# A change to a kernel

A Trainium2 kernel in Tile. Each change is traced through the code before it is run; then its result is given, and at the end why.

## The inputs

From the reference program:

~~~python
D_MODEL = 1024
BATCH = 1
SEQ = 512
DEPTH = 1
CHUNK = 64
QBLK = 128
N_MIXERS = 4
N_MEM = 256
ATT_HEADS = 16
ATT_HD = D_MODEL // ATT_HEADS
ML_HEADS = 4
ML_DK = D_MODEL // 2 // ML_HEADS
ML_DV = D_MODEL // ML_HEADS
GLA_HEADS = 4
GLA_DK = D_MODEL // 2 // GLA_HEADS
GLA_DV = D_MODEL // GLA_HEADS
GLA_RANK = 16
GLA_TAU = 16.0
XA_HEADS = 4
XA_HD = D_MODEL // XA_HEADS
D_FF = 2816
CONV_W = 3
DN_ALPHA = (2.0 * DEPTH) ** 0.25
DN_BETA = (8.0 * DEPTH) ** -0.25
LN_EPS = 1e-5
RMS_EPS = 1e-6
FOX_F_BIAS = 2.0
ML_F_BIAS = 3.0
SB_IN = 3 * D_MODEL
FOX_IN = 3 * D_MODEL + ATT_HEADS
ML_WIDTHS = [ML_HEADS * ML_DK, ML_HEADS * ML_DK, ML_HEADS * ML_DV, ML_HEADS * ML_DV, ML_HEADS, ML_HEADS]
GLA_WIDTHS = [GLA_HEADS * GLA_DK, GLA_HEADS * GLA_DK, GLA_HEADS * GLA_DV, GLA_HEADS * GLA_DV, GLA_RANK]
F32 = jnp.float32
DEPTH_2 = 2
N_A = DEPTH_2 // 2
N_B = DEPTH_2 - N_A
EPS = 1e-6
D_FF_2 = ((8 * D_MODEL + 3 * 256 - 1) // (3 * 256)) * 256
SSM_EXPAND = 2
CONV_W_2 = 4
def setup_inputs(seed=0):
    out = dict(first_inputs(seed))
    for name, value in second_inputs(seed + 1).items():
        if name != "x":
            out[name + "_2"] = value
    return out
def setup_inputs(seed=0):
    import zlib
    import numpy as np
    out = dict(_drawn_inputs(seed))
    spreads = {}
    factors = {'ffn_conv_b': 3.667, 'cmp_pos_k_2': 7.18}
    for name, (base, spread) in spreads.items():
        noise = np.random.default_rng([zlib.crc32(name.encode()), seed]).standard_normal(out[name].shape)
        drawn = base * np.exp(spread * noise) if base else spread * noise
        out[name] = __import__('jax').numpy.asarray(drawn.astype(out[name].dtype))
    for name, factor in factors.items():
        out[name] = (out[name] * factor).astype(out[name].dtype)
    return out
~~~

## The kernel

This version passes the check below. Parts that the changes do not touch are left out, as marked.

~~~python
import math
from contextlib import ExitStack
import numpy as np
import concourse.bass as bass
import concourse.tile as tile
from concourse import mybir
from concourse.masks import make_identity
from concourse._compat import with_exitstack
F32 = mybir.dt.float32
FR = mybir.dt.float32r
BF = mybir.dt.bfloat16
AF = mybir.ActivationFunctionType
ALU = mybir.AluOpType
AX = mybir.AxisListType
P = 128
T = 512
D = 1024
NT = 4
NK = 8
# ... lines 20 to 25 left out
NRAW, NWH = 4, 6
# ... lines 27 to 29 left out
COLS = {}
def _col_layout():
    at = 0
    for name, n in (("ln_g", 24), ("ln_b", 24), ("ffn_conv", 132), ("ffn_conv_b", 44),
                    ("npre_mix", 16), ("npre_ffn", 16), ("npost_mix", 16), ("npost_ffn", 16),
                    ("kv_norm", 8), ("mod_b", 96), ("kv_mod_b", 16), ("c", 8),
                    ("ssm_conv", 96), ("ssm_conv_b", 24), ("ssm_norm", 16), ("ssm_d", 16)):
        COLS[name] = (at, n)
        at += n
    return at
NCOLS = _col_layout()
class Stream:
    def __init__(self, nc, pool, plan, raw_bufs, hl_bufs, ahead):
        self.nc, self.pool, self.plan = nc, pool, plan
        self.rb, self.hb, self.ahead = raw_bufs, hl_bufs, ahead
        self.at = 0
        self.n_dma = 0
        self.n_split = 0
        self.raw = {}
        self.hl = {}
# ... lines 50 to 56 stand in the diff
        w = self.plan[i][2]
        t = self.raw.pop(i)
        h = self.pool.tile([P, 1024], FR, name=f"wh{i}", tag="wh", bufs=self.hb)
        l = self.pool.tile([P, 1024], FR, name=f"wl{i}", tag="wl", bufs=self.hb)
        self.nc.scalar.copy(h[:, :w], t[:, :w])
        self.nc.vector.tensor_sub(l[:, :w], t[:, :w], h[:, :w].bitcast(F32))
        self.hl[i] = (h, l)
    def fill(self, upto):
        upto = min(upto, len(self.plan) - 1)
        while self.n_split <= upto:
            while self.n_dma <= self.n_split:
                self._dma(self.n_dma)
                self.n_dma += 1
            self._split(self.n_split)
            self.n_split += 1
    def group(self, names, aheads):
        at = self.at
        return [self.take(n, a, at) for n, a in zip(names, aheads)]
    def take(self, name, ahead=None, oldest=None):
        i = self.at
        assert self.plan[i][0] == name, (self.plan[i][0], name)
        self.fill(i + (self.ahead if ahead is None else ahead))
        self.at += 1
        oldest = i if oldest is None else oldest
        while self.n_dma < min(self.n_split + self.rb, len(self.plan)):
# ... lines 82 to 85 left out
        return self.hl.pop(i)
def run_gens(*gens):
    live = [[g, float(next(g)), 0.0] for g in gens]
    stuck = set()
    while live:
# ... lines 91 to 93 left out
        try:
            c = next(e[0])
# ... lines 96 to 108 left out
def kernel_body(ctx: ExitStack, tc: tile.TileContext, ins, out, dbg=None):
    nc = tc.nc
    dbg = dbg or {}
    mm = nc.tensor.matmul
    V, S, G = nc.vector, nc.scalar, nc.gpsimd
    cp = ctx.enter_context(tc.tile_pool(name="cp", bufs=1))
    wp = ctx.enter_context(tc.tile_pool(name="wp", bufs=1))
    bp = ctx.enter_context(tc.tile_pool(name="bp", bufs=1))
    sp = ctx.enter_context(tc.tile_pool(name="sp", bufs=4))
    pp = ctx.enter_context(tc.tile_pool(name="pp", bufs=8, space=bass.MemoryType.PSUM))
# ... lines 119 to 124 left out
    def gt(shape=(P, 1024), dt=F32, name="g"):
        return bp.tile(list(shape), dt, name=nm(name), tag="g", bufs=NG)
    def st(shape=(P, 512), dt=F32, name="s"):
        return bp.tile(list(shape), dt, name=nm(name), tag="s", bufs=NS)
    def bank(name="b"):
        return pp.tile([P, 512], F32, name=nm(name), tag="b", bufs=8)
    def small(w, name, bufs=3):
        return sp.tile([P, w], F32, name=nm(name), tag=name, bufs=bufs)
    def xt_pair():
        h = bp.tile([P, NK, T], FR, name=nm("xTh"), tag="xTh", bufs=1)
        l = bp.tile([P, NK, T], FR, name=nm("xTl"), tag="xTl", bufs=1)
        return h, l
    def f(ap):
        return ap.bitcast(F32)
# ... lines 139 to 143 left out
    G.memset(sbmask, 0.0)
    G.affine_select(out=sbmask, in_=sbmask, compare_op=ALU.is_gt, fill=NEG, base=0,
                    pattern=[[-1, P]], channel_multiplier=1)
    mhalf = cp.tile([P, 1], F32, name="mhalf")
    G.memset(mhalf, -0.5)
    onesr = cp.tile([P, P], FR, name="onesr")
    onesf = onesr.bitcast(F32)
    one = st((P, P), name="one")
    G.memset(one, 1.0)
# ... lines 153 to 158 left out
    G.memset(cmaskb, 0.0)
    G.affine_select(out=cmaskb, in_=cmaskb, compare_op=ALU.is_ge, fill=NEG, base=0,
# ... lines 161 to 164 left out
        at = COLS[name][0] + i
# ... lines 166 to 177 left out
    def plan_ffn(up, down, tag):
        u, d = add(tag + "u", up), add(tag + "d", down)
        j0 = 0
        for n in FFN_GROUPS:
            for j in range(j0, j0 + n):
                plan.extend([u[j], u[NFF + j]])
            for h in range(2):
                plan.extend(d[h * 11 + j0 // 2: h * 11 + (j0 + n) // 2])
# ... lines 186 to 197 left out
    plan += add("nsao", "w_nsao")
    plan_ffn("w_f3u", "w_f3d", "f3")
    ws = Stream(nc, wp, plan, NRAW, NWH, 2)
    def mm3(o, lh, ll, rh, rl, start, stop):
        mm(o, lh, rl, start=start, stop=False)
        mm(o, lh, rh, start=False, stop=False)
        mm(o, ll, rh, start=False, stop=stop)
    def split(psrc, h, l, scale=None):
        if scale is None:
            S.copy(h, psrc)
            V.tensor_sub(l, psrc, f(h))
        else:
            S.mul(h, psrc, scale)
            V.scalar_tensor_tensor(l, psrc, scale, f(h), ALU.mult, ALU.subtract)
    def ws_unit(b, u, x, c0, c1):
        h, l = u
        for k in range(NK):
            sl = slice(k * P, (k + 1) * P)
            mm3(b[:, c0:c1], h[:, sl], l[:, sl], x[0][:, k, c0:c1], x[1][:, k, c0:c1],
                k == 0, k == NK - 1)
    def staggered(names, unit, evac, rest):
        us = ws.group(names, [0] * len(names))
        bs = [bank() for _ in us]
        rest = list(rest)
        for q in range(len(us) + 1):
            while rest and rest[0][0] <= q:
                rest.pop(0)[1]()
                if not rest:
                    ws.fill(ws.at + 1)
# ... lines 227 to 232 left out
    def ws_stage(name, n, x, evac, stag=0, tail=None):
        yield n * 5.2
        if stag:
            yield from staggered([name] * stag, [lambda u, b, c: ws_unit(b, u, x, *c)] * stag, evac, tail)
        for q in range(stag, n):
            u = ws.take(name)
# ... lines 239 to 242 left out
    def drive(gen):
        for _ in gen:
            pass
    def ts_mm(b, u, kk, kt, t, start, stop):
        h, l = u
        sl = slice(t * P, (t + 1) * P)
        mm3(b, kt[0][:, sl], kt[1][:, sl], h[:, kk * 512:(kk + 1) * 512],
# ... lines 250 to 256 left out
    def down(name, kts, half0, half1, stages=(), last=True):
        n = len(kts) // 2
        yield n * 10.4
        bs = [bank() for _ in range(NT)]
        for u in range(n):
            while kts[2 * u] is None or kts[2 * u + 1] is None:
                yield None
            w = ws.take(name)
            for t in range(NT):
                for kk in range(2):
                    ts_mm(bs[t], w, kk, kts[2 * u + kk], t, u == 0 and kk == 0, u == n - 1 and kk == 1)
# ... lines 268 to 271 left out
        for u in range(n - nl):
            w = ws.take(name)
            for t in range(NT):
                for kk in range(2):
                    ts_mm(bs[t], w, kk, kts[2 * u + kk], t, u == 0 and kk == 0, u == n - 1 and kk == 1)
# ... lines 277 to 280 left out
        if nl:
            wl = ws.group([name] * nl, [0] * (nl - 1) + [NWH - nl])
        for t in range(NT):
            if nl:
                for i, w in enumerate(wl):
                    u = n - nl + i
                    for kk in range(2):
                        ts_mm(bs[t], w, kk, kts[2 * u + kk], t, u == 0 and kk == 0, u == n - 1 and kk == 1)
# ... lines 289 to 294 left out
    def to_xT(src, t, x, ga, gb):
        sl = slice(t * P, (t + 1) * P)
        x32 = gt((P, NK, P), name="x32")
# ... lines 298 to 304 left out
        for q in range(2):
            ks = slice(4 * q, 4 * q + 4)
            S.copy(x[0][:, ks, sl], x32[:, ks, :])
            V.tensor_sub(x[1][:, ks, sl], x32[:, ks, :], f(x[0][:, ks, sl]))
    def rstd(var, eps, name="rs"):
# ... lines 310 to 312 left out
        G.tensor_tensor(r, ve, mhalf, ALU.pow)
        return r
    def rstd_sum(ss):
        ve = small(1, "ve")
        V.tensor_scalar(ve, ss, 1.0 / D, RMS_EPS, ALU.mult, ALU.add)
        r = small(1, "rs")
        G.tensor_tensor(r, ve, mhalf, ALU.pow)
        return r
    h = [None] * NT
    hsp = tc.dram_tile([T, D], F32, name="hsp")
    modc = cp.tile([P, 112], F32, name="modc")
    cs = cp.tile([P, 8], F32, name="cs")
    class Mods:
        def __init__(self):
# ... lines 327 to 329 left out
            self.raw, self.acc, self.pend = [], None, None
            self.limit, self.idle = 0, 0
        def _load(self, upto):
            while self.loaded < min(upto, len(self.order)):
                r = st(name="mraw")
                nc.scalar.dma_start(r, ins["w_mod"][self.order[self.loaded]])
                self.raw.append(r)
# ... lines 337 to 340 left out
        def _step(self):
# ... lines 342 to 352 left out
            r = self.raw.pop(0)
# ... lines 354 to 374 left out
        def _reduce(self, i, acc):
            b = bank()
            for q in range(4):
                mm(b[:, q:q + 1], acc[:, q * P:(q + 1) * P], onesf[:, 0:1], start=True, stop=True)
# ... lines 379 to 381 left out
    def diag_prep(cl, n):
        gh = sp.tile([P, n], FR, name=nm("gh"), tag="gh", bufs=2)
        gl = small(n, "gl", bufs=2)
# ... lines 385 to 387 left out
        for src in (f(gh), gl):
            d = st((P, n, P), FR, name="dg")
# ... lines 390 to 393 left out
    def diag_rows(ds):
        b = bank()
        for q, d in enumerate(ds):
            mm(b, onesr, d.rearrange("p a b -> p (a b)"), start=q == 0, stop=q == 1)
        return b
    def gate_row(gate, npost):
        name, idx = npost
        gc = small(8, "gc", bufs=2)
        V.tensor_mul(gc, modc[:, gate * 8:gate * 8 + 8], col(name, idx * 8, 8))
        gp = gt(name="gp")
        for hf in range(2):
            ds = diag_prep(gc[:, hf * 4:hf * 4 + 4], 4)
            yield gp
            S.copy(gp[:, hf * 512:(hf + 1) * 512], diag_rows(ds))
        yield gp
    rows = {}
    def row(key, i):
        t = gt(name="row")
# ... lines 412 to 416 left out
    def ln_half(t, b, hf):
        sl = slice(hf * 512, (hf + 1) * 512)
        V.scalar_tensor_tensor(h[t][:, sl], h[t][:, sl], ALPHA, b, ALU.mult, ALU.add)
        if hf == 0:
            stats[t] = small(12, "bst", bufs=5)
        V.bn_stats(stats[t][:, hf * 6:(hf + 1) * 6], h[t][:, sl])
    def ln_stat(t):
        mv = small(2, "mv")
        V.bn_aggr(mv, stats.pop(t))
        stats[t] = mv, rstd(mv[:, 1:2], LN_EPS)
    def ln_norm(t, cut=512):
        mv, r = stats.pop(t)
        xh = gt(name="xh")
# ... lines 430 to 436 left out
    for q in range(4):
        r = wp.tile([P, 1024], F32, name=f"xraw{q}", tag="raw", bufs=NRAW)
        nc.sync.dma_start(r, ins["xT"][:, 2 * q:2 * q + 2, :].rearrange("p k t -> p (k t)"))
        if q == 0:
            ws._dma(0)
            ws.n_dma = 1
        r3 = r.rearrange("p (k t) -> p k t", k=2)
        S.copy(x[0][:, 2 * q:2 * q + 2, :], r3)
        V.tensor_sub(x[1][:, 2 * q:2 * q + 2, :], r3, f(x[0][:, 2 * q:2 * q + 2, :]))
        if q == 0:
            ws._split(0)
            ws.n_split = 1
    vs = [gt(name="v") for _ in range(NT)]
    def v_proj():
        yield 8 * 5.2
        for hf in range(2):
            bs = [bank() for _ in range(NT)]
            for u in range(4):
                w = ws.take("sbv")
# ... lines 456 to 460 left out
            for t in range(NT):
                S.copy(vs[t][:, hf * 512:(hf + 1) * 512], bs[t])
# ... lines 463 to 467 left out
    def sb_dense(j):
        yield 10.4
        for which in range(2):
            w = ws.take("sbqk")
            b = bank()
            for k in range(NK):
                sl = slice(k * P, (k + 1) * P)
                mm3(b, w[0][:, sl], w[1][:, sl], x[0][:, k, :], x[1][:, k, :], k == 0, k == NK - 1)
                if k % 2:
                    yield 1.3
            o = gt((P, 2, T), FR, name="qk")
            split(b, o[:, 0, :], o[:, 1, :])
            qk[j, which] = o
    def sb_a(j):
        yield 2 * 2.2
        q, k = qk.pop((j, 0)), qk.pop((j, 1))
        for hh in range(2):
            r = slice(hh * 64, hh * 64 + 64)
            for gi, grp in enumerate(SB_GRP):
                b = bank()
                at = 0
                for i in grp:
# ... lines 490 to 492 left out
                    mm(o, q[r, 0, tl], k[r, 1, :w], start=True, stop=False)
                    mm(o, q[r, 0, tl], k[r, 0, :w], start=False, stop=False)
                    mm(o, q[r, 1, tl], k[r, 0, :w], start=False, stop=False)
                    mm(b[:, at + w - P:at + w], identb, sbmask, start=False, stop=True)
# ... lines 497 to 513 left out
    def sb_b(j):
        yield 2 * 3.5
        ob = bank()
        for hh in range(2):
            wt = {}
            for grp in ((0,), (1,), (2, 3)):
# ... lines 520 to 527 left out
                S.copy(o[:, :at], b[:, :at])
                at = 0
                for s in grp:
                    wt[s] = o[:, at:at + (NT - s) * P]
# ... lines 532 to 534 left out
            for s in range(NT):
                mm(ob[hh * 64:hh * 64 + 64, s * P:], vs[s][:, c:c + 64], wt[s],
                   start=s == 0, stop=s == NT - 1)
                yield 0.6
        for i in range(NT):
            sk.pop((j, 0, i)), sk.pop((j, 1, i))
        o = gt((P, 2, T), FR, name="att")
        split(ob, o[:, 0, :], o[:, 1, :])
# ... lines 543 to 547 left out
    def mem_dma(eng):
        for q in range(2):
            r = gt((P, 4, 256), name="memraw")
            eng.dma_start(r, ins["memT"][:, 4 * q:4 * q + 4, :])
            memraw.append(r)
    def mem_split():
        memT.clear()
        for r in memraw:
            mh, ml = gt((P, 4, 256), FR, name="mh"), gt((P, 4, 256), FR, name="ml")
            S.copy(mh, r)
# ... lines 558 to 560 left out
    def mem_k():
        yield 8 * 2.6
        for i in range(8):
            w = ws.take("mk")
            b = bank()
            for k in range(NK):
                sl = slice(k * P, (k + 1) * P)
                m = memT[k // 4]
                mm3(b[:, :256], w[0][:, sl], w[1][:, sl], m[0][:, k % 4, :], m[1][:, k % 4, :],
# ... lines 570 to 624 left out
    for it in range(10):
        ws.hook = (lambda i: mods.step(2)) if it < 8 else None
# ... lines 627 to 640 left out
        if it == 9:
            load_h(ins["x"])
            mixo, lst, tail = ln_stage("mixo", att, 0)
# ... lines 644 to 656 left out
    def xa_scores(hp):
# ... lines 658 to 665 left out
        for t in range(NT):
# ... lines 667 to 677 left out
            sm = small(2, "sm")
# ... lines 679 to 697 left out
        for hh in range(2):
# ... lines 699 to 726 left out
    xao, lst, tail = ln_stage("xao", att, 1)
# ... lines 728 to 736 left out
    ws.hook = lambda i: mods.step(2)
    def conv3(b, i):
        c = st(name="c3")
        S.activation(c, b, AF.Identity, bias=col("ffn_conv_b", i), scale=col("ffn_conv", 2 * 44 + i))
# ... lines 741 to 790 left out
        S.activation(xh[t], h[t], AF.Square, accum_out=ss)
# ... lines 792 to 813 left out
    def ada(sc, sh, gname, gidx):
        a = small(8, "adaA", bufs=3)
        V.scalar_tensor_tensor(a, modc[:, sc * 8:sc * 8 + 8], 1.0, col(gname, gidx * 8, 8), ALU.add, ALU.mult)
        return (lambda k: a[:, k:k + 1]), (lambda k: modc[:, sh * 8 + k:sh * 8 + k + 1])
    ws.hook = None
# ... lines 819 to 826 left out
    tail = tails(stages, 1, 4)
# ... lines 828 to 843 left out
        S.activation(xb[r], b[r], AF.Identity, bias=dtb[:, 0:1])
        S.activation(u[r], xb[r], AF.Abs)
        S.activation(u[r], u[r], AF.Exp, scale=-1.0)
# ... lines 847 to 886 left out
        S.activation(c, b, AF.Identity, bias=col("ssm_conv_b", i), scale=col("ssm_conv", 72 + i))
# ... lines 888 to 920 left out
    class Group:
# ... lines 922 to 1025 left out
        def N(self):
            rb = diag_rows(self.ds)
            for j in range(4):
                jj = 4 * self.g + j
                y = yst[jj // 2][:, j % 2, :]
                V.scalar_tensor_tensor(y, y, col("ssm_norm", jj), rb, ALU.mult, ALU.mult)
            xs.pop(2 * self.g), xs.pop(2 * self.g + 1)
    first = [("B", 0), ("dt", 0), ("C", 0), ("x", 0)]
    dtg = dt_steps()
    def first_evac(q, b):
        in_evac(*first[q], b)
        if q == 1:
            next(dtg)
            next(dtg)
    drive(staggered(["ssm" + k for k, _ in first],
                    [lambda u, b, c, m=32 if k == "dt" else P: in_unit(u, b, *c, m) for k, _ in first],
                    first_evac, tail))
    for i in range(1, 4):
        drive(in_dense([("x", i)]))
        if i < 3:
            next(dtg)
    kts = [None] * 16
    def keep(i):
# ... lines 1049 to 1051 left out
        else:
            o = gt((P, 2, T), FR, name="yT")
            hi, lo = o[:, 0, :], o[:, 1, :]
        S.copy(hi, y)
        V.tensor_sub(lo, y, f(hi))
        kts[i] = (hi, lo)
        if i % 2:
            yst.pop(i // 2)
# ... lines 1060 to 1065 left out
    def scan_steps(g):
        q = Gr[g]
        return [
            [q.P] + ([lambda: next(dtg)] if g == 0 else []),
# ... lines 1070 to 1079 left out
    def post_stage(name, kts, gp, ypart, ab, final=None, done=None):
        yg, s0, r1 = {}, {}, {}
        state = {"x": None}
        def half(t, b, hf):
            sl = slice(hf * 512, (hf + 1) * 512)
            if ypart is None:
                y, src = st(name="yg"), b
            else:
                y = src = ypart[t, hf]
                V.tensor_add(y, y, b)
            ss = small(1, "ss0", bufs=10)
            j = st(name="junk")
            S.activation(j, src, AF.Square, accum_out=ss)
            V.tensor_mul(y, src, gp[:, sl])
            yg[t, hf], s0[t, hf] = y, ss
        def half1(t, b):
            half(t, b, 1)
            ss = small(1, "ss")
            V.tensor_tensor(ss, s0.pop((t, 0)), s0.pop((t, 1)), ALU.add)
            r1[t] = rstd_sum(ss)
        def add(t):
            r = r1.pop(t)
            for hf in range(2):
                sl = slice(hf * 512, (hf + 1) * 512)
                V.scalar_tensor_tensor(h[t][:, sl], yg.pop((t, hf)), r, h[t][:, sl], ALU.mult, ALU.add)
            if final is None:
                rms_a(t)
            else:
                final(t)
        def scale(t):
            rms_c(t)
            if done is not None:
                done(t)
        def turn(t):
            if callable(ab):
                ab(t, xh.pop(t))
                return
            if state["x"] is None:
                state["x"] = xt_pair()
            to_xT(xh.pop(t), t, state["x"], *ab)
        stages = [(0, add)] if final else [(1, rms_b), (2, turn), (1, scale), (0, add)]
        return down(name, kts, lambda t, b: half(t, b, 0), half1, stages), state, tails(stages, 1, 4)
    gpg, gps = gate_row(2, ("npost_mix", 0)), []
    for g in range(4):
# ... lines 1124 to 1129 left out
        if g == 3:
            steps[0] += [lambda: next(gpg)]
            steps[1] += [lambda: next(gpg)]
            steps[2] += [lambda: gps.append(next(gpg))]
# ... lines 1134 to 1138 left out
    gen, pst, tail = post_stage("ssmo", kts, gps[0], None, ada(4, 3, "npre_ffn", 0))
    next(gen)
# ... lines 1141 to 1144 left out
    for u in range(6):
# ... lines 1146 to 1148 left out
        for _ in range(2):
            next(gen)
        for go in rest.pop(0):
            go()
    for go in rest.pop(0):
        go()
    mods.until(11)
    ws.hook = lambda i: mods.step(2)
    for i in range(12, 16):
        keep(i)
    for t in range(NT):
        h[t] = gt(name="h")
        G.dma_start(h[t], hsp[t * P:(t + 1) * P, :])
    drive(gen)
    x = pst["x"]
    kts = None
    if "xm0" in dbg:
        for _, go in tail:
# ... lines 1167 to 1170 left out
    def act2(j, which, b, held):
# ... lines 1172 to 1176 left out
        c = held.pop(0)
        V.tensor_mul(c, c, b)
        o = gt((P, 2, T), FR, name="pT")
        split(c, o[:, 0, :], o[:, 1, :])
        return (o[:, 0, :], o[:, 1, :])
    def ffn2(tag, gate, npost, tail, ab, final=None, done=None):
        yp = {}
        for gi, kk in ffn(tag, act2, tail):
            if gi == 2:
                break
            def part(t, b, hf, gi=gi):
                if gi == 0:
                    yp[t, hf] = st(name="yp")
                    S.copy(yp[t, hf], b)
# ... lines 1191 to 1193 left out
        for gp in gate_row(gate, npost):
            pass
        gen, pst, rest = post_stage(tag + "d", kk, gp, yp, ab, final, done)
        drive(gen)
        return pst["x"], rest
    xr = [None] * NT
    def to_raw(src, t):
        xr[t] = gt((P, NK, P), name="xr")
        for q in range(2):
# ... lines 1203 to 1206 left out
            S.copy(xr[t][:, 4 * q:4 * q + 4, :], b.rearrange("p (k t) -> p k t", k=4))
    def affine(t, dst, tmp, ga, gb):
        sl = slice(t * P, (t + 1) * P)
        for k in range(NK):
            if k % 4 < 2:
                S.activation(tmp[:, k, :], xr[t][:, k, :], AF.Identity, bias=gb(k), scale=ga(k))
            else:
                V.tensor_scalar(tmp[:, k, :], xr[t][:, k, :], ga(k), gb(k), ALU.mult, ALU.add)
            if k % 4 == 3:
                ks = slice(k - 3, k + 1)
                S.copy(dst[0][:, ks, sl], tmp[:, ks, :])
                V.tensor_sub(dst[1][:, ks, sl], tmp[:, ks, :], f(dst[0][:, ks, sl]))
    state = {"x": None}
    def kv_after(t, src):
        if state["x"] is None:
            state["x"] = xt_pair()
            state["ab"] = ada(13, 12, "kv_norm", 0)
        to_raw(src, t)
        tmp = gt((P, NK, P), name="x32")
        affine(t, state["x"], tmp, *state["ab"])
# ... lines 1227 to 1230 left out
    _, tail = ffn2("f2", 5, ("npost_ffn", 0), tail, kv_after, done=spill0)
    x = state["x"]
    ws.hook = None
# ... lines 1234 to 1243 left out
    G.memset(camask, 0.0)
    G.affine_select(out=camask, in_=camask, compare_op=ALU.is_ge, fill=NEG, base=0,
                    pattern=[[-1, P]], channel_multiplier=1)
    cpmask = cp.tile([P, NT, 32], BF, name="cpmask")
    G.memset(cpmask, 0.0)
    for t in range(NT):
        G.affine_select(out=cpmask[:, t, :], in_=cpmask[:, t, :], compare_op=ALU.is_ge, fill=NEG,
# ... lines 1251 to 1254 left out
    def kv_evac(cg, t, b):
        if cg == 0:
            kvd[t] = gt((P, 8, 2, 64), name="kvd")
            S.copy(kvd[t], b.rearrange("p (e d) -> p e d", e=8).unsqueeze(2).to_broadcast([P, 8, 2, 64]))
            return
        br = cg - 1
        if br == 0:
            kk_[t] = st((P, 2, 4, 64), name="kk")
        S.copy(kk_[t][:, br], b[:, :256].rearrange("p (e d) -> p e d", e=4))
        if t % 2 == 0:
            vHL[br, t // 2] = gt((P, 2, 4, P), FR, name="vHL")
        v4 = vHL[br, t // 2][:, t % 2]
        src = b[:, 256:].rearrange("p (e d) -> p e d", e=4)
        S.copy(v4[:, :, 0:64], src)
        V.tensor_sub(v4[:, :, 64:128], src, f(v4[:, :, 0:64]))
    wl = ws.group(["wkv"] * 4, [0] * 3 + [2])
    for t in range(NT):
# ... lines 1272 to 1277 left out
        if t < 2:
            tail[t][1]()
    wl = None
    def kv_rest():
        yield 8 * 5.2
        for cg in (1, 2):
            bs = [bank() for _ in range(NT)]
            for u in range(4):
                w = ws.take("wkv")
# ... lines 1287 to 1295 left out
    def cmp_x():
        yield 32 * 0.11
        for ty in range(2):
            xt = [gt((P, 8, 4, 32), name="X") for _ in range(2)]
            G.memset(xt[1][:, :, :, 31:32], 0.0)
            for e in range(4):
# ... lines 1302 to 1305 left out
                for r in range(2):
                    rs = slice(r * 64, r * 64 + 64)
                    v = b[rs].rearrange("p (u l r) -> p r l u", l=8, r=2)[:, r]
                    for ab in range(2):
                        n = 32 - ab
                        V.tensor_tensor(xt[ab][rs, :, e, :n], v[:, :, ab:],
                                        pe[rs, ty, ab].unsqueeze(2).to_broadcast([64, 8, n]), ALU.add)
                yield 0.44
            for ab in range(2):
                xh_, xl_ = gt((P, 8, P), FR, name="XH"), gt((P, 8, P), FR, name="XL")
                v = xt[ab].rearrange("p l e u -> p l (e u)")
                S.copy(xh_, v)
# ... lines 1318 to 1322 left out
    def rotary(v, n, t):
# ... lines 1324 to 1326 left out
        G.tensor_tensor(ta[:, :, 0:8], v[:, :, 8:16], sn[:, 0:8].unsqueeze(1).to_broadcast([P, n, 8]), ALU.mult)
        G.tensor_tensor(ta[:, :, 8:16], v[:, :, 0:8], sn[:, 8:16].unsqueeze(1).to_broadcast([P, n, 8]), ALU.mult)
        G.tensor_tensor(v[:, :, 0:16], v[:, :, 0:16], c, ALU.mult)
        G.tensor_tensor(v[:, :, 0:16], v[:, :, 0:16], ta, ALU.add)
    for t in range(NT):
        rotary(kk_[t].rearrange("p b e d -> p (b e) d"), 8, t)
    qA, qB = ada(7, 6, "npre_mix", 1)
    x = xt_pair()
    KB = st((P, 2, 64), name="KB")
    G.memset(KB, 0.0)
    VB = st((P, 2, P), FR, name="VB")
    hT = {}
    hsd = {}
    def compress(ty):
        b = bank()
        for q in range(4):
            w = ws.take("cmp")
            for i in range(4):
                kt = 4 * q + i
                xh_, xl_ = XX[ty, kt // 8]
                mm3(b[:, :256], xh_[:, kt % 8], xl_[:, kt % 8], w[0][:, i * 256:(i + 1) * 256],
# ... lines 1348 to 1354 left out
    def compress2(ty):
# ... lines 1356 to 1359 left out
        S.copy(hT[ty].rearrange("p a b -> p (a b)"), b[:, :256])
    def compress3():
        b = bank()
        for hf in range(2):
            for q in range(2):
                mm(b[hf * 64:hf * 64 + 64, :P], w2[:, 0, q], hT[0][:, q], start=q == 0, stop=q == 1)
        for gp in range(2):
            S.copy(KB[0:64, gp, 0:32], b[0:64, gp * 64:gp * 64 + 32])
            S.copy(KB[64:128, gp, 32:64], b[64:128, gp * 64 + 32:gp * 64 + 64])
        b = bank()
        for gp in range(2):
            for hf in range(2):
                for q in range(2):
                    mm(b[hf * 64:hf * 64 + 64, gp * 64:gp * 64 + 64], hT[1][:, q, gp * 64:gp * 64 + 64], w2[:, 1, q],
                       start=q == 0, stop=q == 1)
        v = b[:, :P].rearrange("p (g d) -> p g d", g=2)
        S.copy(VB[:, :, 0:64], v)
        V.tensor_sub(VB[:, :, 64:128], v, f(VB[:, :, 0:64]))
# ... lines 1378 to 1380 left out
    def k_stack(br, gp):
        b = bank()
        for t in range(NT):
            nc.tensor.transpose(b[:, t * P:(t + 1) * P],
                                kk_[t][:, br, 2 * gp:2 * gp + 2].rearrange("p e d -> p (e d)"), ident)
        yield
        for hh in range(2):
            o = Kx[br, 2 * gp + hh] = xk[br][:, 2 * hh:2 * hh + 2] if gp else gt((P, 2, T), FR, name="K")
            S.copy(o[hh * 64:hh * 64 + 64, 0], b[hh * 64:hh * 64 + 64])
        yield
        for hh in range(2):
            o = Kx[br, 2 * gp + hh]
            rs = slice(hh * 64, hh * 64 + 64)
            ro = slice(64 - hh * 64, 128 - hh * 64)
            V.tensor_sub(o[rs, 1], b[rs], f(o[rs, 0]))
            G.tensor_copy(o[ro], f(o[rs]))
    qt = [gt(name="q") for _ in range(NT)]
    gts = st((P, NT, 48), name="gts")
    gb = {}
    def gates_mm():
        w = ws.take("nsag")
        b = bank()
        in_unit(w, b, 0, T, 48)
# ... lines 1404 to 1406 left out
    def gates_tr():
        sg = gb.pop(0)
# ... lines 1409 to 1412 left out
    pc, pcT, cs_, qc = {}, {}, {}, {}
    def queries(hf, between):
        w = ws.group(["nsaq"] * 4, [0] * 4)
        hs = slice(hf * 512, (hf + 1) * 512)
        def turn(t):
            b = bank()
            for pr in range(4):
                nc.tensor.transpose(b[:, pr * P:(pr + 1) * P],
                                    qt[t][:, hf * 512 + pr * P:hf * 512 + (pr + 1) * P], ident)
            qc[t] = st(name="qc")
            S.copy(qc[t], b)
            rotary(qt[t][:, hs].rearrange("p (e d) -> p e d", e=8), 8, t)
        for t in range(NT):
# ... lines 1426 to 1430 left out
            S.mul(qt[t][:, hs], b, 0.125)
# ... lines 1432 to 1436 left out
    def cmp_scores(hf, t):
        tp, i = t // 2, t % 2
        if i == 0:
            cs_[hf, tp] = bank("cs")
            mm(cs_[hf, tp].rearrange("p (t e c) -> p t e c", t=2, e=8), identb,
               cpmask[:, 2 * tp:2 * tp + 2].unsqueeze(2).to_broadcast([P, 2, 8, 32]), start=True, stop=False)
        b, q = cs_[hf, tp], qc.pop(t)
        for pr in range(4):
            at = i * 256 + pr * 64
            mm(b[:, at:at + 64], q[:, pr * P:(pr + 1) * P], KB[:, hf], start=False, stop=i == 1 and pr == 3)
    def cmp_soft_a(hf, tp):
        b = cs_.pop((hf, tp)).rearrange("p (e c) -> p e c", e=16)
# ... lines 1449 to 1455 left out
    def cmp_soft_b(hf, tp):
        p = pc[hf, tp]
        sm = small(16, "csm", 2)
        V.tensor_reduce(sm, p, AX.X, ALU.add)
        V.tensor_scalar(sm, sm, 1e-30, None, ALU.max)
        V.reciprocal(sm, sm)
        g3 = gts[:, 2 * tp:2 * tp + 2, 24 * hf:24 * hf + 24].rearrange("p t (e b) -> p t e b", b=3)[:, :, :, 0]
        V.tensor_tensor(sm.rearrange("p (t e) -> p t e", t=2), sm.rearrange("p (t e) -> p t e", t=2), g3, ALU.mult)
        G.tensor_tensor(p, p, sm.unsqueeze(2).to_broadcast([P, 16, 32]), ALU.mult)
    def cmp_turn(hf, q):
# ... lines 1466 to 1470 left out
        if q:
            pc.pop((hf, 0)), pc.pop((hf, 1))
        yield
        o = pcT[2 * hf + q] = spare(1, "pcT")
        S.copy(o[:, 0, :], b)
        yield
        V.tensor_sub(o[:, 1, :], b, f(o[:, 0, :]))
    def spare(q, name):
        return wp.tile([P, 2, T], FR, name=nm(name), tag=("wh", "wl", "raw")[q], bufs=(NWH, NWH, NRAW)[q])
    Qs, sc, pt, nx, px, ob = {}, {}, {}, {}, {}, {}
    kts = [None] * 8
    sbank = []
    def q_stack(pr):
        b = bank()
        for t in range(NT):
            nc.tensor.transpose(b[:, t * P:(t + 1) * P], qt[t][:, pr * P:(pr + 1) * P], ident)
        yield
        o = Qs[pr] = spare(0, "Qs")
        for hh in range(2):
            rs = slice(hh * 64, hh * 64 + 64)
            S.copy(o[rs, hh], b[rs])
        yield
        for hh in range(2):
            rs = slice(hh * 64, hh * 64 + 64)
            ro = slice(64 - hh * 64, 128 - hh * 64)
            V.tensor_sub(o[ro, hh], b[rs], f(o[rs, hh]))
    A_GRP = ((3,), (0, 2), (1,))
    def at_s(it, q):
        pr, hh, br = it
        K = Kx[br, 2 * (pr // 4) + hh]
        qs = Qs[pr][:, hh]
        b = sbank[q]
        at = 0
        for i in A_GRP[q]:
# ... lines 1505 to 1507 left out
            mm(o, qs[:, tl], K[:, 1, :w], start=True, stop=False)
            mm(o, qs[:, tl], K[:, 0, :w], start=False, stop=False)
            mm(b[:, at + w - P:at + w], identb, camask, start=False, stop=True)
# ... lines 1511 to 1514 left out
        at = 0
        for i in A_GRP[q]:
            w = (i + 1) * P
            V.tensor_reduce(nx[it][:, i:i + 1], sbank[q][:, at:at + w], AX.X, ALU.max, negate=True)
            at += w
    def at_x(it, q):
        if q == 0:
            px[it] = {}, small(4, "asm", 4), gt(name="p")
        tiles, sm, big = px[it]
        p = big[:, q * 512:(q + 1) * 512] if q < 2 else st((P, 256), name="p")
        at = 0
        for i in A_GRP[q]:
            w = (i + 1) * P
            S.activation(p[:, at:at + w], sbank[q][:, at:at + w], AF.Exp, bias=nx[it][:, i:i + 1],
                         accum_out=sm[:, i:i + 1])
            tiles[i] = p[:, at:at + w]
            at += w
    def at_g(it):
        pr, hh, br = it
        sm = px[it][1]
        V.reciprocal(sm, sm)
# ... lines 1536 to 1549 stand in the diff
        for s_ in T_GRP[q]:
            for i in range(s_, NT):
                nc.tensor.transpose(b[:, at + (i - s_) * P:at + (i - s_ + 1) * P],
                                    tiles[i][:, s_ * P:(s_ + 1) * P], ident)
            at += (NT - s_) * P
        if q == 0:
            pt[it] = []
        if q == 2:
            px.pop(it)
        pt[it].append((b, at))
    def at_l(it):
        banks, pt[it] = pt[it], {}
        for q, (grp, (b, at)) in enumerate(zip(T_GRP, banks)):
            o = spare(q, "pT")
            split(b[:, :at], o[:, 0, :at], o[:, 1, :at])
            at = 0
            for s_ in grp:
                w = (NT - s_) * P
                pt[it][s_] = o[:, 0, at:at + w], o[:, 1, at:at + w]
                at += w
# ... lines 1570 to 1603 stand in the diff
            at_s(it, q)
            at_m(it, q)
        for q in range(len(A_GRP)):
            at_x(it, q)
        at_g(it)
        at_r(it)
    def first_scores():
        sbank.extend(bank("sc") for _ in A_GRP)
        probs(items[0])
        at_r0(items[0])
        at_r2(items[0])
    def whole(gen, *a):
        return lambda: drive(gen(*a))
    items = [(pr, hh, br) for pr in range(8) for hh in range(2) for br in range(2)]
    queries(0, [[lambda: compress2(0)], [lambda: compress2(1)], [compress3, whole(k_stack, 0, 0)],
                [whole(k_stack, 1, 0)]])
    hT.clear(), hsd.clear(), XX.clear()
    gates_mm()
    for t in range(NT):
        cmp_scores(0, t)
    ws.rb = 1
    queries(1, [[gates_tr, lambda: cmp_soft_a(0, 0), lambda: cmp_soft_a(0, 1), lambda: cmp_exp(0, 0),
                 lambda: cmp_exp(0, 1), whole(q_stack, 0)],
                [lambda: cmp_scores(1, 0), first_scores, lambda: cmp_soft_b(0, 0), lambda: cmp_soft_b(0, 1)],
                [lambda: cmp_scores(1, 1), lambda: probs(items[1]), lambda: cmp_soft_a(1, 0),
                 lambda: cmp_exp(1, 0), whole(q_stack, 1)],
                [lambda: cmp_scores(1, 2), whole(cmp_turn, 0, 0), whole(cmp_turn, 0, 1)]])
    cmp_scores(1, 3)
    xk = xt_pair()
    for q in range(len(A_GRP)):
        at_s(items[2], q)
        at_m(items[2], q)
    cmp_soft_a(1, 1)
# ... lines 1637 to 1645 stand in the diff
        at(1, at_t, 0)
        if gen:
            drive(gen)
            gen = None
        for q in range(len(A_GRP)):
            at(3, at_x, q)
            at(4, at_s, q)
            at(4, at_m, q)
            if q < 2:
                at(1, at_t, q + 1)
            if q == 0:
                at(2, at_r2)
# ... lines 1658 to 1686 stand in the diff
    if "xm1" in dbg:
        for _, go in tail:
            go()
        for t in range(NT):
            nc.sync.dma_start(dbg["xm1"][t * P:(t + 1) * P, :], h[t])
        return
    def store(t):
        nc.sync.dma_start(out[t * P:(t + 1) * P, :], h[t])
    ffn2("f3", 11, ("npost_ffn", 1), tail, None, final=store)
def _ws(w):
    k, m = w.shape
    return w.reshape(k // P, P, m // P, P).transpose(2, 1, 0, 3).reshape(m // P, P, k // P * P)
def _ts(w):
    k, n = w.shape
    return w.reshape(k // 256, 2, P, n // 512, 512).transpose(3, 0, 2, 1, 4).reshape(-1, P, 1024)
def _cols(a):
    return np.ascontiguousarray(a, dtype=np.float32).reshape(-1, P).T
def layout(i):
    i = {k: np.asarray(v) for k, v in i.items()}
    a = {}
    x = i["x"].reshape(T, D)
    a["x"] = x
    a["xT"] = x.T.reshape(NK, P, T).transpose(1, 0, 2)
    a["memT"] = i["mem"].reshape(256, D).T.reshape(NK, P, 256).transpose(1, 0, 2)
# ... lines 1711 to 1732 left out
    order = [(2 * gp + r) * 4 + j for gp in range(2) for j in range(4) for r in range(2)]
# ... lines 1734 to 1740 left out
    ang = np.arange(T, dtype=np.float32)[:, None] * inv[None, :].astype(np.float32)
# ... lines 1742 to 1749 left out
    parts = {
        "ln_g": i["ln_g"], "ln_b": i["ln_b"], "ffn_conv": i["ffn_conv"], "ffn_conv_b": i["ffn_conv_b"],
        "npre_mix": i["norm_pre_mix_2"], "npre_ffn": i["norm_pre_ffn_2"],
        "npost_mix": i["norm_post_mix_2"], "npost_ffn": i["norm_post_ffn_2"],
# ... lines 1754 to 1760 left out
    return {k: np.ascontiguousarray(v) for k, v in a.items()}
def kernel(**inputs):
# ... lines 1763 to 1768 left out
    for name, a in arrays.items():
        feed[f"in_{name}_dram"] = a
        ins[name] = nc.dram_tensor(f"in_{name}_dram", a.shape, mybir.dt.from_np(a.dtype), kind="ExternalInput").ap()
    out = nc.dram_tensor("out_0_dram", (T, D), F32, kind="ExternalOutput").ap()
# ... lines 1773 to 1775 left out
    return r.results[0]["out_0_dram"].reshape(1, T, D)
~~~

## The check

Each version is built for the chip and then run in the instruction-level simulator with its race detector on. The run must end, and the outputs must be finite and agree with the reference within bounds. A version can fail by a data race, a semaphore race, a deadlock, NaN or inf, wrong values, a read of memory that it has not written, or a refusal by the build. The simulator fills memory that was never written with NaN and refuses most reads of bytes that still belong to an earlier tile. Tile gives a tile its slot at its first write; tiles of one tag take their slots in the order in which the code first writes them, while other ready work may be reordered; a deadlock over slots is found when the kernel is built.

## Change 1, to the kernel above

~~~diff
--- before.py
+++ after.py
@@ -50,7 +50,7 @@
         self.hook = None
     def _dma(self, i):
         name, ap, w = self.plan[i]
-        t = self.pool.tile([P, 1024], F32, name=f"raw{i}", tag="raw", bufs=self.rb)
+        t = self.pool.tile([P, 1024], F32, name=f"raw{i}", tag="raw", bufs=NRAW)
         self.nc.sync.dma_start(t[:, :w], ap)
         self.raw[i] = t
     def _split(self, i):
@@ -1536,14 +1536,15 @@
         V.tensor_tensor(sm, sm, gts[:, :, 3 * (2 * pr + hh) + 1 + br], ALU.mult)
     def at_r(it):
         tiles, sm, _ = px[it]
-        for i in (3, 1):
+        for i in (3, 1) if it[0] > 1 else (1,):
             G.tensor_scalar(tiles[i], tiles[i], sm[:, i:i + 1], None, ALU.mult)
     def at_r2(it):
         tiles, sm, _ = px[it]
         V.tensor_scalar(tiles[2], tiles[2], sm[:, 2:3], None, ALU.mult)
     def at_r0(it):
         tiles, sm, _ = px[it]
-        S.mul(tiles[0], tiles[0], sm[:, 0:1])
+        for i in (0,) if it[0] > 1 else (0, 3):
+            S.mul(tiles[i], tiles[i], sm[:, i:i + 1])
     T_GRP = ((0,), (1,), (2, 3))
     def at_t(it, q):
         tiles, b, at = px[it][0], tbank[q], 0
@@ -1570,34 +1571,22 @@
     def at_v(it):
         pr, hh, br = it
         e = 2 * (pr // 4) + hh
+        if (hh, br) == (0, 0):
+            ob[pr] = bank()
+        o = ob[pr][hh * 64:hh * 64 + 64]
         if br == 0:
-            o = ob[0] = bank()
             rs = slice(32 * (2 * (pr % 2) + hh), 32 * (2 * (pr % 2) + hh) + 32)
-            blk = pcT[pr // 2]
-            mm(o, VB[rs, pr // 4], blk[rs, 1], start=True, stop=False)
-            mm(o, VB[rs, pr // 4], blk[rs, 0], start=False, stop=False)
-        o = ob[0]
+            mm3(o, VB[rs, pr // 4, 0:64], VB[rs, pr // 4, 64:128], pcT[pr // 2][rs, 0], pcT[pr // 2][rs, 1],
+                True, False)
         wt = pt.pop(it)
         for s_ in range(NT):
             v = vHL[br, s_ // 2][:, s_ % 2, e]
-            mm(o[:, s_ * P:], v, wt[s_][1], start=False, stop=False)
-            mm(o[:, s_ * P:], v, wt[s_][0], start=False, stop=br == 1 and s_ == NT - 1)
-    def at_c(it):
-        pr, hh, br = it
-        if br == 0:
-            return
-        o = ob[0]
-        if hh == 0:
-            ob["o"] = st(name="o32")
-        tmp = st(name="oc")
-        S.copy(tmp[0:64], o[64:128])
-        V.tensor_add(ob["o"][hh * 64:hh * 64 + 64], o[0:64], tmp[0:64])
+            mm3(o[:, s_ * P:], v[:, 0:64], v[:, 64:128], wt[s_][0], wt[s_][1], False, br == 1 and s_ == NT - 1)
     def at_o(it):
         pr, hh, br = it
         if hh and br:
             k = gt((P, 2, T), FR, name="oT")
-            S.copy(k[:, 0, :], ob["o"])
-            (G if pr < 7 else V).tensor_sub(k[:, 1, :], ob["o"], f(k[:, 0, :]))
+            split(ob.pop(pr), k[:, 0, :], k[:, 1, :])
             kts[pr] = (k[:, 0, :], k[:, 1, :])
     def probs(it):
         for q in range(len(A_GRP)):
@@ -1637,9 +1626,13 @@
     more = {0: (k_stack, 0, 1), 1: (q_stack, 2), 3: (k_stack, 1, 1), 5: (q_stack, 3), 6: (cmp_turn, 1, 0),
             7: (cmp_turn, 1, 1), 9: (q_stack, 4), 13: (q_stack, 5), 17: (q_stack, 6), 21: (q_stack, 7)}
     late = {-1: [lambda: cmp_exp(1, 1)], 0: [lambda: cmp_soft_b(1, 0)], 1: [lambda: cmp_soft_b(1, 1)]}
-    gen = None
+    gen, gp8, nsao = None, gate_row(8, ("npost_mix", 1)), []
+    def nsao_start():
+        ws.rb = NRAW
+        nsao.extend(post_stage("nsao", kts, gp, None, ada(10, 9, "npre_ffn", 1)))
+        next(nsao[0])
     tbank = [bank("tp") for _ in T_GRP]
-    for n in range(-1, len(items) + 1):
+    for n in range(-1, len(items)):
         def at(k, what, *a):
             if 0 <= n + k < len(items):
                 what(items[n + k], *a)
@@ -1658,29 +1651,37 @@
         if n in more:
             gen = more[n][0](*more[n][1:])
             next(gen)
+        if n > 28:
+            next(nsao[0])
         at(0, at_v)
+        if n > 28:
+            next(nsao[0])
         at(3, at_g)
         at(1, at_l)
-        at(-1, at_o)
         at(2, at_r0)
         at(3, at_r)
         if gen:
             next(gen)
-        at(0, at_c)
+        at(0, at_o)
         for go in late.get(n, []):
             go()
+        if 23 <= n < 26:
+            gp = next(gp8)
+        if n == 26:
+            ws.rb = 2
+        if 26 <= n < 29:
+            ws.fill(ws.at + n - 26)
+        if n == 28:
+            nsao_start()
     sbank = tbank = None
     qt = None
     Kx.clear(), vHL.clear(), pcT.clear()
     for t in range(NT):
         kk_[t] = None
-    ws.rb = NRAW
     for t in range(NT):
         h[t] = gt(name="h")
         G.dma_start(h[t], hsp[t * P:(t + 1) * P, :])
-    for gp in gate_row(8, ("npost_mix", 1)):
-        pass
-    gen, pst, tail = post_stage("nsao", kts, gp, None, ada(10, 9, "npre_ffn", 1))
+    gen, pst, tail = nsao
     drive(gen)
     x = pst["x"]
     kts = None
~~~

### Trace

1. Hunks in order.
- `_dma`: tag "raw" takes `bufs=NRAW` (4) instead of `self.rb`.
- `at_r` / `at_r0`: for pr 0 and 1 the scaling of `tiles[3]` moves from GpSimd to ScalarE.
- `at_v`: one PSUM bank `ob[pr]` per head pair, with output `o` on partitions `hh*64:hh*64+64`. `mm3` runs on 64-column halves of `VB` and `vHL`.
- `at_c` is removed; `at_o` splits straight from the bank.
- `nsao_start`, `gp8` are new; the loop ends at n = 31.
- Loop body: `next(nsao[0])` twice for n > 28, `at_o` at offset 0, `next(gp8)` for n 23..25, `ws.rb = 2` and `ws.fill` for n 26..28.
- After the loop: `gate_row` and `post_stage` are gone; `drive(gen)` finishes the started generator.

2. Does the "raw" tag get two depths? `spare` and `xraw` use NRAW, and `_dma` now does too, while `ws.rb` only sets the lookahead. One depth holds throughout.

3. Is every tile scaled once before its transposes? For pr ≤ 1, `at_r` scales 1, `at_r2` scales 2, `at_r0` scales 0 and 3. For pr > 1, `at_r` scales 3 and 1, and the others as before. Item m gets `at_r0` at the end of trip m−2, and `at(1, at_t, 0)` at the start of trip m−1. Item 0 gets it in `first_scores`, item 1 in trip −1. `tiles[3]` is `big[:, 0:512]` in SBUF with an SBUF pointer scalar, the same form as `S.mul(tiles[0], ...)`. All four tiles are covered once.

4. Arithmetic of `at_v`. Before, the stacked hi|lo weight gave four products, summed by `at_c`. Now `mm3` gives hi·lo, hi·hi and lo·hi, dropping lo·lo, a second-order term. `rs` is unchanged: 0:32, 32:64, 64:96, 96:128 for (pr%2, hh) = (0,0), (0,1), (1,0), (1,1). `split` writes `kts[pr]` with head 0 on partitions 0:64 and head 1 on 64:128, the layout `ob["o"]` had. The values agree.

5. Written-bits in `ob[pr]`. Item (pr,0,0) starts with `start=True` on quadrants 0–1 over all 512 columns; item (pr,1,0) starts on quadrants 2–3. The Trainium skill, "PSUM — Partial Sum Buffer", states that the first matmul clears bits only over the bank and the quadrants it writes, and that groups in different quadrants are independent. It also notes that float32r matmuls force the full column group while the clearing still follows the written partitions. Head 0's group has finished before head 1's starts, so its data stays intact either way.

6. Operand legality of the new matmuls. `VB`, `vHL` and the `spare` tiles are all `FR`. For hh = 1 the output starts at PSUM partition 64 with M = 64, so the column tile is 64. Step 5's note says float32r matmuls carry the full column group, which does not fit an output beginning at partition 64. The printed matmuls that write `[64:128]` use other dtypes: `sb_b` has `vs[s]` from `gt(name="v")`, F32; the dtypes of `w2` and `hT` in `compress3` are left out. Every float32r matmul the old `at_v` issued wrote from partition 0. The Trainium skill does not say whether the build refuses this form, so it stands as a possible refusal, first met at trip 2.

7. Row tiles in one bank. For pr odd, hh = 0, the three matmuls with K = 32 at row 64 are followed by K = 128 matmuls into the same quadrants. The old code had the same sequence into one bank, and the full-row matmul overlaps every row group. Head 1's row tile writes other quadrants than head 0's last matmul. No new pairing appears on one quadrant.

8. PSUM slots, tag "b" with 8 banks. `sbank` holds 3 and `tbank` holds 3 through the loop. `ob[pr]` now lives four trips, from n = 4pr to `at_o` at n = 4pr+3, leaving one bank.
- Trips 0–21: `k_stack`, `q_stack`, `cmp_turn` take one bank each. The one from trip 3 is driven at the start of trip 4, before `ob[1]` is written, and `ob[0]` is read at the end of trip 3. The count stays at 8.
- Trips 24, 25: `diag_rows` takes the spare bank and `S.copy` frees it at once.
- Last uses: `at(4, at_s)` ends at n = 27 (item 31), `at(3, at_x)` at n = 28. So the three `sbank` slots come free after trip 28.
- Trip 29: `down` needs `bs`, 4 banks, beside `tbank` (3) and `ob[7]` (1), total 8, provided all four are written. It fits exactly.

9. `gate_row` yields three times: before half 0's copy, before half 1's, and at the end. Trips 23, 24, 25 consume them, so `gp` is fully written before `nsao_start` at n = 28 reads the module-level name `gp` of `kernel_body`, which the loop assigns.

10. `down` in trips 29–31. n = 4 units; `next` in `nsao_start` consumes the first yield. Six more calls follow. The yields inside the first loop (lines 268–271) are left out. With one yield per tile or per unit, unit u needs `kts[2u]`, `kts[2u+1]`; `kts[6]` is set at trip 27 and `kts[7]` at the end of trip 31, and the `while ... is None: yield None` guard holds unit 3 back until then. `half0` reads no `h`, and `add` comes only after unit 3, inside `drive`, after `h[t]` is reloaded.

11. Slots of "wh", "wl" (6 each) and "raw" (4), shared with `spare`.
- Trips 26, 27, 28 split units at, at+1, at+2: three "wh" and three "wl" tiles held until the nsao matmuls.
- "wh" also holds `Qs[7]` (until trip 27), `Qs[6]` (until 23) and the pT tile of q = 0, up to two alive. Trip 27: 2 + 1 + 2 = 5; trip 28: 3 + 2 = 5.
- "wl": `pcT[3]` lives until trip 30, plus two pT and three units: 6 at trip 28. `at_v(n)` precedes `at_l(n+1)`, so one pT is releasable, and a fourth unit at trip 29 can take that slot.
- "raw": `ws.rb = NRAW` lets `take` queue four DMAs ahead while `at_l` still needs a "raw" slot at trips 29, 30. Lines 82–85, which bound that loop and use `oldest`, are left out; a slot deadlock is possible but not shown by printed lines.

12. Removed waits. `at_c` and its `st` tiles go; `split` reads `ob[pr]` on ScalarE then VectorE, and the second depends on the first through `h`.

13. Weighing. Values, written-bits and bank counts close in steps 4, 5 and 8. Two suspicions remain: the float32r matmul with output at partition 64 (step 6), met on every schedule at build time if refused, and a slot deadlock on "raw" or "wl" (step 11), resting on unprinted lines. The first is a new operand form that conflicts with the forced full column group, and it comes before scheduling. The forecast is a refusal by the build.

Verdict before the run: the build refuses it (chance of passing: 35 in 100).

### Result

The version deadlocked.

~~~text
DeadlockException: Deadlock detected!
Tile pT_2034_16794 (needed by I-16795, InstTensorCopy from kernel.py::207) is waiting for a slot of tag 'raw' of pool 'wp' (bufs=4); all of that tag's slots are held by raw285_16744, raw286_16746, raw287_16748, raw288_16750.
If the tiles on a line above must be live at the same time, raise bufs= for their tag or give some of them another tag.
  line 1774, in kernel: with _tile.TileContext(nc) as tc:
~~~

## Trying a fix

Step 11 named this under "raw": `ws.rb = NRAW` in `nsao_start` lets the first nsao `take` at trip 29 write raw285 to raw288, all 4 slots, so pT_2034, in `at_l`, gets none. The raised lookahead must wait until the last `at_l`, at trip 30.

~~~diff
--- before.py
+++ after.py
@@ -1629,5 +1629,4 @@
     gen, gp8, nsao = None, gate_row(8, ("npost_mix", 1)), []
     def nsao_start():
-        ws.rb = NRAW
         nsao.extend(post_stage("nsao", kts, gp, None, ada(10, 9, "npre_ffn", 1)))
         next(nsao[0])
@@ -1679,4 +1678,5 @@
     for t in range(NT):
         kk_[t] = None
+    ws.rb = NRAW
     for t in range(NT):
         h[t] = gt(name="h")
~~~

With `ws.rb` left at 2, the takes of trips 29 and 30 likely hold two unsplit "raw" tiles. The pT being written and the previous one fill the other two slots at most, and `at_v` has already read the previous one. Full lookahead returns after the loop. The early start stays. Remaining risks are "wl", the exact fit of 8 PSUM banks, and the matmuls of step 6, which the deadlock may have hidden. Passing looks more likely than not. Chance of passing: 77 in 100.

The patched version was refused by the build.

~~~text
DOES NOT COMPILE: (Matmult: I-14943)Source Kernel "kernel:"File "kernel.py",line 202 [INTERNAL_ERROR] [NCC_IXCG864] ISA check failed
 6# 0x000055C191EC959B in bin/walrus_driver
[cut]
~~~

### A second try, on top of the first

The slot deadlock is gone; the first patch held, and the refusal step 6 suspected now shows. The printed message, cut after the backtrace, names Matmult I-14943 at line 202, the first `mm` of `mm3`; it names no operand or caller. Likely it is the first hh = 1 call in `at_v`, trip 2, where `o = ob[pr][hh * 64:hh * 64 + 64]` puts a float32r output on partitions 64 to 127. The Trainium skill, "PSUM — Partial Sum Buffer", has float32r matmuls forcing the full column group, which cannot start there. The change's new `o` line set this off. With its output kept at partition 64, head 1 needs a dtype without that forcing. `sb_b` writes the same partitions from F32 `vs`, so an F32 view of head 1's operands keeps the shared bank and the removal of `at_c`.

~~~diff
--- before.py
+++ after.py
@@ -1575,12 +1575,14 @@
             ob[pr] = bank()
         o = ob[pr][hh * 64:hh * 64 + 64]
+        view = f if hh else (lambda a: a)
         if br == 0:
             rs = slice(32 * (2 * (pr % 2) + hh), 32 * (2 * (pr % 2) + hh) + 32)
-            mm3(o, VB[rs, pr // 4, 0:64], VB[rs, pr // 4, 64:128], pcT[pr // 2][rs, 0], pcT[pr // 2][rs, 1],
-                True, False)
+            mm3(o, view(VB[rs, pr // 4, 0:64]), view(VB[rs, pr // 4, 64:128]),
+                view(pcT[pr // 2][rs, 0]), view(pcT[pr // 2][rs, 1]), True, False)
         wt = pt.pop(it)
         for s_ in range(NT):
             v = vHL[br, s_ // 2][:, s_ % 2, e]
-            mm3(o[:, s_ * P:], v[:, 0:64], v[:, 64:128], wt[s_][0], wt[s_][1], False, br == 1 and s_ == NT - 1)
+            mm3(o[:, s_ * P:], view(v[:, 0:64]), view(v[:, 64:128]), view(wt[s_][0]), view(wt[s_][1]),
+                False, br == 1 and s_ == NT - 1)
     def at_o(it):
         pr, hh, br = it
~~~

Both operands of each head 1 matmul become F32 views of the same bytes, so all three products remain and no new tile, bank or wait is needed. Head 0 keeps float32r from partition 0. The new risk is the F32 form with K = 32 on rows 32 or 96, since `sb_b` shows only the output side; a refusal resting on the tile's shape rather than its dtype would persist. Value or race faults behind the build step are also possible, but passing is more likely. Chance of passing: 76 in 100.

The patched version passed the check.

The pass bears out the second try's likely reading: only operand dtype changed, so the tile's shape was not at fault. Both faults are cured for the check; nothing ran on a chip. Head 1 gives up float32r and trips 29 to 31 full prefetch. "must wait until the last `at_l`" is unproven: waiting sufficed. "likely hold two unsplit" guessed at left-out lines; no run counted slots.

## Why change 1 failed

By the check's rule, tiles of one tag are first written in code order, so a prefetch written before `at_l` takes its slots first, and after trip 28 a prefetched "raw" tile is freed only when a later `take` splits it. Before the change `ws.rb = 1` held through the loop and left `spare` its share.

The second rule joins step 5's note on float32r and column groups with the build's refusal: a float32r output that starts at partition 64 is refused at code generation. The old `at_v` wrote its float32r output from partition 0.

On a chip. The build stops while the instructions are being ordered, so no program exists and nothing reaches a chip.

The trace in hindsight. Step 11 reached the place and left it open: "a slot deadlock is possible but not shown by printed lines". It left the count to unprinted lines, although the printed loop condition with `ws.rb = NRAW` already allows 4 raw tiles, which the message then shows held, plus the q = 2 pT: 5 against `bufs=4` at trip 29.

Step 9 calls `gp` a module-level name; it is a local of `kernel_body`, which `nsao_start` reads when it is called.

Step 6 was right to suspect the float32r output at partition 64: the second run was refused, and the patched version passes with head 1's operands viewed as F32. Step 13 had the order wrong. "it comes before scheduling" is false: the slot deadlock stopped the build first, and the refusal came at code generation, once the deadlock was gone.

Step 11 also placed a fourth split unit at trip 29. By the printed `fill`, the first `take` reaches only unit at+2, which trip 28 had already split; the fourth unit comes with the next `take`, whose trip rests on the left-out yields. The message shows raw285 still unsplit when the pT needs its slot.

To carry over. When a change raises a weight stream's prefetch depth, or starts the next stage, inside a loop that borrows slots of the same tag, add the prefetched tiles that only later code releases to the borrowed ones at each overlapping trip and compare with `bufs`. A deadlock found while instructions are ordered says nothing about operand forms that code generation checks later: look separately for float32r outputs that start above partition 0.
